# A change to a kernel

A Trainium2 kernel in raw Bass. Each change is traced through the code before it is run; then its result is given, and at the end why.

## The inputs

From the reference program:

~~~python
D_MODEL = 1024
BATCH = 1
SEQ = 256
DEPTH = 1
DEC_BATCH = 1
DEC_SEQ = 64
PAST_LEN = 256
CHUNK = 64
QBLOCK = 128
RMS_EPS = 1e-6
SSM_GROUPS = 32
SSM_GROUP_CH = 16
SSM_WIDTH = SSM_GROUPS * SSM_GROUP_CH
SSM_STATE = 64
DT_MIN = 0.001
DT_MAX = 0.1
MLA_HEADS = 8
QK_NOPE = 64
QK_ROPE = 32
QK_HEAD = QK_NOPE + QK_ROPE
V_HEAD = 64
Q_LORA = 384
KV_LORA = 256
ROPE_BASE = 10000.0
MLA_WIDTH = MLA_HEADS * V_HEAD
MEM_TOKENS = 256
MEM_HEADS = 4
MEM_HEAD = 128
MEM_WIDTH = MEM_HEADS * MEM_HEAD
N_BRANCHES = 3
IN_WIDTH = SSM_WIDTH + Q_LORA + KV_LORA + QK_ROPE + MEM_WIDTH + N_BRANCHES * D_MODEL
N_EXPERT_GROUPS = 4
EXPERTS_PER_GROUP = 8
N_EXPERTS = N_EXPERT_GROUPS * EXPERTS_PER_GROUP
TOP_K_IN_GROUP = 2
EXPERT_FF = 256
kernel_name = "hybrid_s5_mla_memxattn_hiermoe_stream_step"
~~~

The reference program's inputs, by name, type and shape:

~~~text
x_prompt: float32 [1, 256, 1024]
x_sample: float32 [1, 64, 1024]
cache_mla_ckv: float32 [1, 1, 256, 256]
cache_mla_kpe: float32 [1, 1, 256, 32]
cache_ssm_re: float32 [1, 1, 32, 64]
cache_ssm_im: float32 [1, 1, 32, 64]
cache_mem_k: float32 [1, 1, 256, 4, 128]
cache_mem_v: float32 [1, 1, 256, 4, 128]
mem_prompt: float32 [1, 256, 1024]
g_attn: float32 [1, 1024]
w_in: float32 [1, 1024, 4768]
ssm_a_re: float32 [1, 32, 64]
ssm_a_im: float32 [1, 32, 64]
ssm_log_dt: float32 [1, 32]
ssm_b_re: float32 [1, 32, 64, 16]
ssm_b_im: float32 [1, 32, 64, 16]
ssm_c_re: float32 [1, 32, 16, 64]
ssm_c_im: float32 [1, 32, 16, 64]
ssm_d: float32 [1, 512]
w_glu: float32 [1, 512, 2048]
g_qlat: float32 [1, 384]
w_uq: float32 [1, 384, 768]
g_kvlat: float32 [1, 256]
w_ukv: float32 [1, 256, 1024]
g_qn: float32 [1, 96]
g_kn: float32 [1, 96]
w_o_mla: float32 [1, 512, 1024]
g_mem: float32 [1, 1024]
w_mem_kv: float32 [1, 1024, 1024]
g_mqn: float32 [1, 128]
g_mkn: float32 [1, 128]
w_o_mem: float32 [1, 512, 1024]
w_out: float32 [1, 1024, 1024]
g_ffn: float32 [1, 1024]
w_rg: float32 [1, 1024, 4]
b_rg: float32 [1, 4]
w_re: float32 [1, 1024, 32]
b_re: float32 [1, 4, 8]
w_e1: float32 [1, 32, 1024, 256]
w_e3: float32 [1, 32, 1024, 256]
w_e2: float32 [1, 32, 256, 1024]
~~~

## The kernel

This version passes the check below. Parts that the changes do not touch are left out, as marked.

~~~python
import math
from contextlib import ExitStack
import numpy as np
import concourse.bass as bass
from concourse import mybir
F32 = mybir.dt.float32
U32 = mybir.dt.uint32
I32 = mybir.dt.int32
ALU = mybir.AluOpType
ACT = mybir.ActivationFunctionType
AX = mybir.AxisListType
D = 1024
KD = D // 128
SEQ, DEC, PAST, MEMT = 256, 64, 256, 256
TOK = SEQ + DEC
TILES = [(0, 128), (128, 128), (256, 64)]
NT = len(TILES)
G, CH, ST = 32, 16, 64
GP = G // 2
WIN, NWIN = 64, TOK // 64
H, NOPE, ROPE, QK, VH = 8, 64, 32, 96, 64
QL, KVL = 384, 256
MH, MD = 4, 128
EPS = 1e-6
SCALE_MLA = 1.0 / math.sqrt(QK)
SCALE_MEM = 1.0 / math.sqrt(MD)
NEG = -1e30
NG, EPG = 4, 8
NE, FF = NG * EPG, 256
B = 64
NJ = (TOK - 1) // B
NOV = (2 * TOK - NE) // B
# ... lines 33 to 38 left out
DGROUPS = [(0, 3), (3, 3), (6, 2)]
# ... lines 40 to 46 left out
CONST, NCONST = layout([("ident", 128), ("upper", 128), ("ones", 128), ("rope", 3 * 2 * ROPE),
                        ("mask0", 128), ("mask1", 256), ("iotab", B), ("iotablk", NBLK), ("iotae", NE),
                        ("sel_b", 2), ("sel_c", 4), ("valid", NT), ("tokid", NT), ("half", 8)])
def constants():
# ... lines 51 to 58 left out
    inv = (10000.0 ** (-np.arange(ROPE // 2, dtype=np.float32) / (ROPE // 2))).astype(np.float32)
    rope = np.zeros((128, 3, 2, ROPE), np.float32)
# ... lines 61 to 76 left out
    put("half", np.full((128, 8), -0.5))
    return c
CHUNKS = [("u0", KD, 256), ("u1", KD, 256), ("ql", KD, QL), ("kv", KD, KVL + ROPE), ("qm0", KD, 256),
          ("qm1", KD, 256), ("mk0", KD, 256), ("mk1", KD, 256), ("mv0", KD, 256), ("mv1", KD, 256)]
SLOT_OF = [n % 3 for n in range(len(CHUNKS))]
def over_d(name, kt, per_tile, slots):
    CHUNKS.extend((f"{name}{g}", kt, per_tile * nd) for g, (d0, nd) in enumerate(DGROUPS))
    SLOT_OF.extend(slots)
over_d("gateC", KD, 128, (1, 2, 0))
CHUNKS += [("ukv", 2, H * (NOPE + VH)), ("uq", 3, H * QK)]
# ... lines 87 to 97 stand in the diff
MEM_UNITS = [("mem", t, h, 2) for t in range(NT) for h in (0, 2)]
MLA_UNITS = ([("mla", 0, h, 4) for h in (0, 4)] + [("mla", 1, h, 2) for h in (0, 2, 4, 6)]
             + [("mla", 2, h, 1) for h in range(H)])
KQ_UNITS = [("k", j, half) for j in range(5) for half in (0, 1)] + [("q", t, half) for t in range(NT) for half in (0, 1)]
KQ_LAG, KQ_BUFS = 2, 4
RING = 5
def key_blocks(unit):
    kind, t = unit[0], unit[1]
    if kind == "mem":
# ... lines 107 to 120 stand in the diff
    def beat():
        nonlocal beats
        if beats % S5_EVERY == 0:
            out.extend(("turn", q) for q in [next(turns, None)] if q is not None)
        beats += 1
    def fill(n=1):
        for _ in range(n):
            if fills:
                out.append(fills.pop(0))
    def attention(kind, units, order_fill):
        for step, m in attention_order(units):
# ... lines 132 to 135 left out
    fills = [("gateC", d) for d in range(KD)]
    for src in range(2):
# ... lines 138 to 147 left out
    fills = [("outC", d) for d in range(KD)]
# ... lines 149 to 154 left out
    for n in range(len(KQ_UNITS) + KQ_LAG):
        if n < len(KQ_UNITS):
            out.append(("kq", n))
        if n % 2 == 1:
            fill()
        if n >= KQ_LAG:
# ... lines 161 to 167 stand in the diff
        out.append(("outB", d))
        beat()
    out.extend(("turn", q) for q in turns)
    return out
S5_EVERY = 4
MIDDLE = middle()
def emptier(unit):
    if unit[0] in ("mem", "mla"):
        return {"S": "act", "PT": "act", "O": "dve", "OT": "act"}[unit[1]]
    return "dve" if unit[0].startswith("out") else "act"
def units_in_order():
    out = [("par", "act")]
    out += [(("xT", t, g), "act") for t in range(NT) for g in range(2)]
    out += [(("u", m), "act") for m in range(4)]
    out += [((c, t), "act") for c in ("ql", "kv", "qm0", "qm1") for t in range(NT)]
    out += [(("memT", t, g), "act") for t in range(2) for g in range(2)]
    out += [((c, t), "act") for c in ("mk0", "mk1", "mv0", "mv1") for t in range(2)]
# ... lines 185 to 194 stand in the diff
def last_use():
    out = {f"u{n}": ("u", 2 * n + 1) for n in range(2)}
    out |= {c: (c, NT - 1) for c in ("ql", "kv", "qm0", "qm1")}
    out |= {c: (c, 1) for c in ("mk0", "mk1", "mv0", "mv1")}
    out |= {"ukv": ("kq", 9), "uq": ("kq", len(KQ_UNITS) - 1)}
    for g, (d0, nd) in enumerate(DGROUPS):
        for br in "CB":
            out |= {f"gate{br}{g}": (f"gate{br}", d0 + nd - 1), f"out{br}{g}": (f"out{br}", d0 + nd - 1)}
        out |= {f"glu{g}": ("gluv", d0 + nd - 1), f"gateA{g}": ("gateA", d0 + nd - 1), f"wout{g}": ("wout", g, NT - 1)}
# ... lines 204 to 209 left out
NORM_WIDTH = {"x": D, "m": D, "ql": QL, "ck": KVL, "qm": MD, "mk": MD, "kq": QK, "f": D}
NORM_HEADS = {"x": 1, "m": 1, "ql": 1, "ck": 1, "qm": MH, "mk": MH, "kq": 4, "f": 1}
NORMS_BEFORE_S5 = NORM_NO["ql", 0]
def norm_rows(key):
    kind, n = key
# ... lines 215 to 220 left out
class Steps:
    def __init__(self, eng, own):
        self.eng, self.own, self.count = eng, own, {}
    def mark(self, ins, sem=None, by=1):
        sem = self.own if sem is None else sem
        ins.then_inc(sem, by)
        self.count[sem] = self.count.get(sem, 0) + by
        return sem, self.count[sem]
    def after(self, *marks):
        for sem, n in marks:
            self.eng.wait_ge(sem, n)
def build(nc, a, o, scratch):
    ctx = ExitStack()
    with ctx:
        def sem(name):
            return ctx.enter_context(nc.semaphore(name))
        def alloc(stack, name, shape, dt=F32):
            return stack.enter_context(nc.sbuf_tensor(name, shape, dt))
        def width(shape):
            return 4 * int(np.prod(shape[1:]))
        def overlay(stack, *groups):
            out, sizes = {}, [sum(width(s) for _, s in g) for g in groups]
            for n, group in enumerate(groups):
                own = stack if n == len(groups) - 1 else ExitStack()
                for name, shape in group:
                    if name in out:
                        alloc(own, f"{name}_again", shape)
                    else:
                        out[name] = alloc(own, name, shape)
                if n == len(groups) - 1:
                    if sizes[n] < max(sizes):
                        alloc(own, f"pad_{group[0][0]}", [128, (max(sizes) - sizes[n]) // 4])
                else:
                    own.close()
            return out
        v = overlay(ctx, [("X0", [128, NT, D])], [("qT", [128, H, TOK])], [("X", [128, NT, D])])
        X0, qT, X = v["X0"], v["qT"], v["X"]
        cst = alloc(ctx, "cst", [128, NCONST])
        sums = alloc(ctx, "sums", [128, len(NORMS), 4])
        rstd = alloc(ctx, "rstd", [128, len(NORMS), 4])
        means = alloc(ctx, "means", [128, len(NORMS), 4])
        grow = alloc(ctx, "grow", [128, D])
        junk = ctx.enter_context(nc.sbuf_tensor("junk", [128, D], mybir.dt.bfloat16))
        pre = ExitStack()
# ... lines 265 to 272 stand in the diff
        gsmall = alloc(pre, "gsmall", [128, QL + KVL + 2 * QK + 2 * MD])
        s5par = alloc(pre, "s5par", [128, 5, GP])
        s5tmp = alloc(pre, "s5tmp", [128, 24, GP])
        cosT = alloc(pre, "cosT", [128, GP, WIN])
        sinT = alloc(pre, "sinT", [128, GP, WIN])
        wB = alloc(pre, "wB", [128, 2, 4, 128])
        wC = alloc(pre, "wC", [128, 2, 4, 128])
        dskip = alloc(pre, "dskip", [128, 4])
        rotA = alloc(pre, "rotA", [128, 2, TOK])
        rotB = alloc(pre, "rotB", [128, 2, TOK])
        rotC = alloc(pre, "rotC", [128, 2, TOK])
        hS = alloc(pre, "hS", [128, 2, 2, TOK])
        carry = alloc(pre, "carry", [128, 2, 3, 4])
        finals = alloc(pre, "finals", [128, 2, 2, GP])
        soft = alloc(pre, "soft", [128, 4, 3, 4])
        v = overlay(pre, [("Hn", [128, NT, D])],
                    [("bbar", [128, 2, GP, CH]), ("btmp", [128, 4, GP, CH])],
                    [("KQ", [128, KQ_BUFS, 4, QK]), ("ropet", [128, 2, 2, 4, ROPE])],
                    [("gateB", [128, KD, TOK]), ("mtmp", [128, 2, TOK])])
        Hn, bbar, btmp, KQ, ropet, gateB, mtmp = (v[k] for k in ("Hn", "bbar", "btmp", "KQ", "ropet", "gateB", "mtmp"))
        v = overlay(pre, [("s5raw", [GP, 5, 128]), ("dtraw", [GP, 2]), ("braw", [128, 2, GP, CH]),
                          ("bpad", [128, 2, GP, 2, CH]), ("craw", [128, 2, 4, ST]), ("cpad", [128, 2, 4, 2, ST])],
                    [("P", [128, 2, 512]), ("PT", [128, 2, 512]), ("O", [128, NT, 512])])
        s5raw, dtraw, braw, bpad, craw, cpad = (v[k] for k in ("s5raw", "dtraw", "braw", "bpad", "craw", "cpad"))
        P, PT, O = v["P"], v["PT"], v["O"]
        kv = [("mk", [128, 2, 2, 512]), ("mv", [128, 2, 2, 512]), ("qmem", [128, NT, MH * MD])]
        v = overlay(pre, kv + [("mem", [128, 2, D]), ("memT", [128, KD, MEMT])],
# ... lines 300 to 309 stand in the diff
        h2 = alloc(moe, "h2", [128, NT, D])
        h2T = alloc(moe, "h2T", [128, KD, TOK])
        wr = alloc(moe, "wr", [128, KD, NG + NE])
        brow = alloc(moe, "brow", [128, NG + NE])
        E13 = [alloc(moe, f"E13_{i}", [128, 2, KD, FF]) for i in range(4)]
        E2 = [alloc(moe, f"E2_{i}", [128, 2, D]) for i in range(4)]
        xg = alloc(moe, "xg", [B, 2, D])
        xT = alloc(moe, "xT", [128, 2, KD, B])
        tg = alloc(moe, "tg", [128, 2, 2, B])
        ug = alloc(moe, "ug", [128, 2, 2, B])
        hid = alloc(moe, "hid", [128, 2, 2, B])
        yb = alloc(moe, "yb", [B, 2, D])
        lg = alloc(moe, "lg", [128, NT, 40])
        r8 = alloc(moe, "r8", [128, 4, NT, 8])
        i8 = alloc(moe, "i8", [128, 2, NT, 8], U32)
        rs = alloc(moe, "rs", [128, 24, NT])
        ex4 = alloc(moe, "ex4", [128, 3, NT, NG])
        prod = alloc(moe, "prod", [128, NT, EPG, NG])
        Ek = alloc(moe, "Ek", [128, 3, NT, NE])
        rk = alloc(moe, "rk", [128, 8, NT, NE])
        cnt = alloc(moe, "cnt", [128, 6, NE])
        tp = alloc(moe, "tp", [128, 4, NT, NE])
        ohs = alloc(moe, "ohs", [128, 2, NT, B])
        ohb = alloc(moe, "ohb", [128, 4, NT, NBLK])
        idx = alloc(moe, "idx", [B, NBLK], U32)
        idx_ov = alloc(moe, "idx_ov", [B, 2], U32)
        pos = alloc(moe, "pos", [128, 2, NT], U32)
        ovcmp = alloc(moe, "ovcmp", [1, NOV, NE])
        ovf = alloc(moe, "ovf", [1, 2, NOV])
        ovi = alloc(moe, "ovi", [1, NOV + 1], I32)
        rows = alloc(moe, "rows", [128, 2, NT, D])
        PS = ctx.enter_context(nc.psum_tensor("PS", [128, 8, 512], F32))
        BU, YB = 5, 7
        def const(name, rows_=128):
            x, y = CONST[name]
            return cst[0:rows_, x:y]
        ident = const("ident")
        rope = const("rope").rearrange("p (n c d) -> p n c d", n=3, c=2)
        g_ql = gsmall[:, 0:QL]
        g_kv = gsmall[:, QL:QL + KVL]
        o1 = QL + KVL
        g_qn, g_kn = gsmall[:, o1:o1 + QK], gsmall[:, o1 + QK:o1 + 2 * QK]
        g_mq, g_mk = gsmall[:, o1 + 2 * QK:o1 + 2 * QK + MD], gsmall[:, o1 + 2 * QK + MD:]
        names = """x_loaded params_loaded const_loaded gains_loaded mem_loaded s5_loaded cache_loaded
            gffn_loaded router_loaded psum_full emptied_act emptied_dve sums_ready rstd_ready h_ready mem_ready
            s5_raw_ready s5_scaled s5_mag_ready s5_reduced s5_sin_ready s5_den s5_rden s5_tables s5_padded
            bu_full bu_free h_state y_full y_skipped y_square y_inner y_tanh z_ready finals_copied finals_full
            finals_out ql_ready ck_ready qm_ready mk_ready scores_max kq_ready merged h2_ready
# ... lines 358 to 360 left out
            stored pe_passed pool_passed act_step dve_step pool_step dve_moe ov_half""".split()
        s = {n: sem(n) for n in names}
        chunk_loaded = [sem(f"chunk_loaded{i}") for i in range(WSLOTS)]
        expert_loaded = [sem(f"expert_loaded{i}") for i in range(4)]
        def bank(key):
            return PS[:, UNIT_NO[key] % RING, :]
        def emptied_at(n):
            who = UNITS[n][1]
            return s["emptied_" + who], sum(1 for _, w in UNITS[:n + 1] if w == who)
        def chunk(name, kt, cols):
            return W[SLOT_OF[CHUNK_NO[name]]][:, 0:kt * cols].rearrange("p (k n) -> p k n", k=kt)
        def chunk_view(name):
            _, kt, cols = CHUNKS[CHUNK_NO[name]]
            return chunk(name, kt, cols)
        def chunk_source(name):
            w_in = a["w_in"][0].rearrange("(p k) n -> p k n", k=KD)
            w_mem = a["w_mem_kv"][0].rearrange("(p k) n -> p k n", k=KD)
            dst = chunk_view(name)
            cols = CHUNKS[CHUNK_NO[name]][2]
            first = {"u0": C_U, "u1": C_U + 256, "ql": C_QL, "kv": C_KV, "qm0": C_QM, "qm1": C_QM + 256}
            if name in first:
                return [(dst, w_in[:, :, first[name]:first[name] + cols])]
            if name[:2] in ("mk", "mv"):
                c = (512 if name[1] == "v" else 0) + 256 * int(name[2])
                return [(dst, w_mem[:, :, c:c + cols])]
# ... lines 386 to 389 left out
            d0, nd = DGROUPS[int(name[-1])]
# ... lines 391 to 404 left out
        def chunk_loaded_at(name):
            n = CHUNK_NO[name]
            return chunk_loaded[SLOT_OF[n]], 16 * sum(DMAS_OF[m] for m in range(n + 1) if SLOT_OF[m] == SLOT_OF[n])
# ... lines 408 to 413 left out
        def _(sp):
            st = Steps(sp, None)
            stored = []
            def store(dst, src):
                stored.append(st.mark(sp.dma_start(dst, src), s["stored"], 16))
            def load_chunk(n):
                if FORMER[n] is not None:
                    sp.wait_ge(s["psum_full"], UNIT_NO[LAST_USE[CHUNKS[FORMER[n]][0]]] + 1)
                for dst, src in chunk_source(CHUNKS[n][0]):
                    sp.dma_start(dst, src).then_inc(chunk_loaded[SLOT_OF[n]], 16)
# ... lines 424 to 427 left out
            sp.dma_start(grow[:], a["g_attn"][0].partition_broadcast(128)).then_inc(s["gains_loaded"], 16)
# ... lines 429 to 448 left out
            for dst, name in ((g_ql, "g_qlat"), (g_kv, "g_kvlat"), (g_qn, "g_qn"), (g_kn, "g_kn"), (g_mq, "g_mqn"), (g_mk, "g_mkn")):
                sp.dma_start(dst, a[name][0].partition_broadcast(128)).then_inc(s["gains_loaded"], 16)
            for n in range(2):
                r = slice(128 * n, 128 * n + 128)
                sp.dma_start(ckv[:, 2 + n, 0:KVL], a["cache_mla_ckv"][0][0][r, :]).then_inc(s["cache_loaded"], 16)
                sp.dma_start(ckv[:, 2 + n, KVL:], a["cache_mla_kpe"][0][0][r, :]).then_inc(s["cache_loaded"], 16)
# ... lines 455 to 459 left out
            for n in range(3, CHUNK_NO["mv1"] + 1):
                load_chunk(n)
            for t, (f, n) in enumerate(TILES):
                sp.wait_ge(s["ck_ready"], t + 1)
                j = KEY_OF_TILE[t]
                store(o["ckv_p"][f:f + n, :] if t < 2 else o["ckv_s"], ckv[0:n, j, 0:KVL])
                store(o["kpe_p"][f:f + n, :] if t < 2 else o["kpe_s"], ckv[0:n, j, KVL:])
            for t in range(2):
# ... lines 468 to 474 stand in the diff
                sp.dma_start(X[0:n, t, :], xp[f:f + n, :] if t < 2 else xs).then_inc(s["x_loaded"], 16)
            sp.wait_ge(s["h_ready"], NT)
            sp.dma_start(grow[:], a["g_ffn"][0].partition_broadcast(128)).then_inc(s["gffn_loaded"], 16)
# ... lines 478 to 484 stand in the diff
            st.after(stored[-1])
            sp.dma_start(wr[:, :, 0:NG], a["w_rg"][0].rearrange("(p k) n -> p k n", k=KD)).then_inc(s["router_loaded"], 16)
            sp.dma_start(wr[:, :, NG:], a["w_re"][0].rearrange("(p k) n -> p k n", k=KD)).then_inc(s["router_loaded"], 16)
            sp.dma_start(brow[:, 0:NG], a["b_rg"][0].partition_broadcast(128)).then_inc(s["router_loaded"], 16)
            sp.dma_start(brow[:, NG:], a["b_re"][0].rearrange("g e -> (g e)").partition_broadcast(128)).then_inc(s["router_loaded"], 16)
            def load_expert(u, e):
                for n in range(2):
# ... lines 492 to 495 left out
            for t, (f, n) in enumerate(TILES):
                sp.wait_ge(s["h2_ready"], t + 1)
                sp.dma_start(scratch["h2"][f:f + n, :], h2[0:n, t, :]).then_inc(s["h2_stored"], 16)
# ... lines 499 to 527 left out
            for t, (f, n) in enumerate(TILES):
                sp.wait_ge(s["out_ready"], t + 1)
                store(o["y_p"][f:f + n, :] if t < 2 else o["y_s"], X[0:n, t, :])
            st.after(stored[-1])
        @block.tensor
        def _(pe):
            mm = nc.tensor.matmul
            def begin(key):
                n = UNIT_NO[key]
                if n >= RING:
                    pe.wait_ge(*emptied_at(n - RING))
                return bank(key)
            def end(ins):
                ins.then_inc(s["psum_full"], 1)
            def use(name):
                sem_, value = chunk_loaded_at(name)
                pe.wait_ge(sem_, value)
                return chunk_view(name)
            def emptied(key):
                pe.wait_ge(*emptied_at(UNIT_NO[key]))
# ... lines 548 to 560 left out
            def feature_major(key, w, cols, rhs, kt):
                out = begin(key)
                for k in range(kt):
                    ins = mm(out[:, 0:TOK], w[:, k, cols:cols + 128], rhs[:, k, :], start=(k == 0), stop=(k == kt - 1))
                end(ins)
            def token_major(key, w, c0, cols, lhs, f, n, kt):
                out = begin(key)
                for k in range(kt):
                    ins = mm(out[0:n, 0:cols], lhs[:, k, f:f + n], w[:, k, c0:c0 + cols], start=(k == 0), stop=(k == kt - 1))
                end(ins)
# ... lines 571 to 680 left out
            def query_latents(t):
# ... lines 682 to 684 left out
                for k in range(3):
                    ins = nc.tensor.transpose(out[:, n * k:n * k + n], qlat[0:n, t, 128 * k:128 * k + 128], ident[0:n, 0:n])
                end(ins)
            def key_latents(j):
# ... lines 689 to 694 left out
                for k in range(2):
                    ins = nc.tensor.transpose(out[:, n * k:n * k + n], ckv[0:n, j, 128 * k:128 * k + 128], ident[0:n, 0:n])
                end(ins)
            def latents_up(m):
                what, j, half = KQ_UNITS[m]
                if m == 0:
                    emptied(("ckT", 4))
                if what == "k":
                    f, n = KEYS[j]
                    token_major(("kq", m), use("ukv"), 512 * half, 512, ckT, f, n, 2)
                else:
                    f, n = TILES[j]
                    token_major(("kq", m), use("uq"), 384 * half, 384, qlT, f, n, 3)
# ... lines 708 to 715 left out
            def branch(kind, d):
                g = min(d // 3, 2)
                col = 128 * (d - DGROUPS[g][0])
                if kind.startswith("gate"):
                    feature_major((kind, d), use(f"{kind}{g}"), col, hT, KD)
                else:
                    if d == 0:
                        emptied(("mem" if kind == "outC" else "mla", "OT", NT - 1))
                    feature_major((kind, d), use(f"{kind}{g}"), col, oTmem if kind == "outC" else oTmla, 4)
            run = {"turn": s5_turn, "mkT": memory_keys, "qmT": memory_queries, "qlT": query_latents, "ckT": key_latents,
                   "kq": latents_up, "kqT": heads_transposed}
            for kind, *which in MIDDLE:
                if kind in ("mem", "mla"):
                    attention(kind, MEM_UNITS if kind == "mem" else MLA_UNITS, *which)
                elif kind in run:
                    run[kind](*which)
                else:
                    branch(kind, *which)
            s5_y(GP - 1)
            pe.wait_ge(s["finals_copied"], GP)
            pe.wait_ge(s["bu_free"], GP)
            for n in range(4):
                ins = nc.tensor.transpose(PS[0:GP, BU, 128 * n:128 * n + 128], finals[:, n // 2, n % 2, :], ident)
            ins.then_inc(s["finals_full"], 1)
            pe.wait_ge(s["z_ready"], 4)
            for g, (d0, nd) in enumerate(DGROUPS):
                for d in range(d0, d0 + nd):
# ... lines 743 to 764 stand in the diff
                for t2 in range(t):
                    mm(out[:, NE * t:NE * t + NE], const("ones"), Ek[:, 2, t2, :], start=(t2 == 0), stop=False)
                mm(out[:, NE * t:NE * t + NE], const("upper"), Ek[:, 2, t, :], start=(t == 0), stop=True)
            for t in range(NT):
# ... lines 769 to 771 left out
            out = begin("table")
# ... lines 773 to 776 left out
            pe.wait_ge(s["emptied_dve"], sum(1 for _, w in UNITS if w == "dve"))
# ... lines 778 to 842 left out
        def _(act):
# ... lines 844 to 846 left out
            def full(key):
                act.wait_ge(s["psum_full"], UNIT_NO[key] + 1)
                return bank(key)
            def empty(dst, src, func=ACT.Copy, **kw):
                return st.mark(fn(dst, src, func, **kw), s["emptied_act"])
# ... lines 852 to 883 left out
            fn(s5tmp[:, 6, :], s5tmp[:, 4, :], ACT.Sin, scale=0.5).then_inc(s["s5_sin_ready"], 1)
# ... lines 885 to 904 left out
            for n in range(4):
                dst = wB[:, n] if n < 2 else wC[:, n - 2]
# ... lines 907 to 912 left out
            def attention(kind, units, step, m):
                unit0, oT = (0, oTmem) if kind == "mem" else (len(MEM_UNITS), oTmla)
                if step == "OT":
                    f, n = TILES[m]
                    empty(oT[:, :, f:f + n], full((kind, "OT", m))[:, 0:4 * n].rearrange("p (j n) -> p j n", j=4))
                    return
                _, t, h0, nh = units[m]
                n = TILES[t][1]
                kb = key_blocks(units[m])
                nk = sum(kb)
                if step == "S":
                    src = full((kind, "S", m))
                    act.wait_ge(s["scores_max"], unit0 + m + 1)
                    w = (unit0 + m) % 4
                    scale = 1.0 if kind == "mla" and t < 2 else SCALE_MEM if kind == "mem" else SCALE_MLA
                    for h in range(nh):
                        ins = fn(P[0:n, m % 2, nk * h:nk * h + nk], src[0:n, nk * h:nk * h + nk], ACT.Exp,
                                 bias=soft[0:n, w, 0, h:h + 1], scale=scale, accum_out=soft[0:n, w, 1, h:h + 1])
                        st.mark(ins, s["emptied_act"] if h == nh - 1 else None)
                elif step == "PT":
                    src = full((kind, "PT", m))
                    if kb[-1] == 128:
                        empty(PT[:, m % 2, 0:n * nh * len(kb)], src[:, 0:n * nh * len(kb)])
                    else:
                        whole = n * (len(kb) - 1)
                        st.mark(fn(PT[:, m % 2, 0:whole], src[:, 0:whole], ACT.Copy))
                        empty(PT[0:kb[-1], m % 2, whole:whole + n], src[0:kb[-1], whole:whole + n])
            def query_latents(t):
                f, n = TILES[t]
                if t == 0:
                    act.wait_ge(s["stored"], 16 * 10)
                empty(qlT[:, :, f:f + n], full(("qlT", t))[:, 0:3 * n].rearrange("p (k n) -> p k n", k=3))
            def key_latents(j):
                f, n = KEYS[j]
                empty(ckT[:, :, f:f + n], full(("ckT", j))[:, 0:2 * n].rearrange("p (k n) -> p k n", k=2))
            def latents_up(m):
                what, j, half = KQ_UNITS[m]
                src = full(("kq", m))
                dst = KQ[:, m % KQ_BUFS]
                if what == "k":
                    n = KEYS[j][1]
                    view = src[0:n, :].rearrange("p (h d) -> p h d", h=4)
                    m1 = st.mark(fn(dst[0:n, :, 0:NOPE], view[:, :, 0:NOPE], ACT.Copy))
                    m2 = st.mark(fn(dst[0:n, :, NOPE:], ckv[0:n, j, None, KVL:].broadcast_to([n, 4, ROPE]), ACT.Copy))
                    empty(V[0:n, j, 256 * half:256 * half + 256].rearrange("p (h d) -> p h d", h=4), view[:, :, NOPE:])
                    sumsq(("kq", m), [dst[0:n, h, :] for h in range(4)], m1, m2)
                else:
                    n = TILES[j][1]
                    m1 = empty(dst[0:n].rearrange("p h d -> p (h d)"), src[0:n, 0:4 * QK])
                    sumsq(("kq", m), [dst[0:n, h, :] for h in range(4)], m1)
            def heads_transposed(m):
                what, j, half = KQ_UNITS[m]
                f, n = KEYS[j] if what == "k" else TILES[j]
                dst = kT if what == "k" else qT
                if (what, j, half) == ("q", 0, 0):
                    act.wait_ge(s["y_filled"], 16 * len(FILLS))
                empty(dst[0:QK, 4 * half:4 * half + 4, f:f + n],
                      full(("kqT", m))[0:QK, 0:4 * n].rearrange("p (h n) -> p h n", h=4))
            run = {"mkT": memory_keys, "qmT": memory_queries, "qlT": query_latents, "ckT": key_latents,
                   "kq": latents_up, "kqT": heads_transposed}
            for kind, *which in MIDDLE:
                if kind in ("mem", "mla"):
                    attention(kind, MEM_UNITS if kind == "mem" else MLA_UNITS, *which)
# ... lines 976 to 982 stand in the diff
            for t in range(4):
                act.wait_ge(s["y_skipped"], t + 1)
                fn(gelu[:, t, :], uT[:, t, :], ACT.Square).then_inc(s["y_square"], 1)
            for t in range(4):
                act.wait_ge(s["y_inner"], t + 1)
                fn(gelu[:, t, :], gelu[:, t, :], ACT.Tanh, scale=math.sqrt(2 / math.pi)).then_inc(s["y_tanh"], 1)
            for d in range(KD):
# ... lines 990 to 1002 stand in the diff
            fn(ex4[:, 1], ex4[:, 0], ACT.Exp).then_inc(s["logits_exp"], 1)
            act.wait_ge(s["logits_in"], 2)
            fn(rs[:, 5, :], rs[:, 4, :], ACT.Exp).then_inc(s["logits_exp"], 1)
            def x_copy(par, e, first):
# ... lines 1007 to 1010 left out
            def gate(par, e, first):
# ... lines 1012 to 1014 left out
                fn(tg[:, par].rearrange("p j n -> p (j n)"), PS[:, 2 + par, 0:2 * B], ACT.Tanh, scale=0.5)\
# ... lines 1016 to 1036 left out
            with act.Fori(0, NOV) as i:
                with act.If(i < blocks):
# ... lines 1039 to 1041 left out
                    fn(tg[:, 0].rearrange("p j n -> p (j n)"), PS[:, 2, 0:2 * B], ACT.Tanh, scale=0.5).then_inc(s["ov_tanh"], 1)
# ... lines 1043 to 1047 left out
        def _(dve):
            st = Steps(dve, s["dve_step"])
            V_ = nc.vector
            def full(key):
                dve.wait_ge(s["psum_full"], UNIT_NO[key] + 1)
                return bank(key)
            def link(ins, sem_=None):
                st.after(st.mark(ins, sem_))
            def norm(key):
                dve.wait_ge(s["rstd_ready"], NORM_NO[key] + 1)
                return rstd[0:norm_rows(key), NORM_NO[key], 0:NORM_HEADS[key[0]]]
            def scaled_rows(dst, src, r, gain, ready):
# ... lines 1060 to 1069 stand in the diff
            gmem = memT[:, 0:4, :].rearrange("p k n -> p (k n)")
            dve.wait_ge(s["mem_loaded"], 16 * 3)
            for t in range(2):
                scaled_rows(mem[:, t, :], mem[:, t, :], norm(("m", t)), gmem, s["mem_ready"])
            dve.wait_ge(s["s5_den"], 1)
            V_.reciprocal(s5tmp[:, 11, :], s5tmp[:, 10, :]).then_inc(s["s5_rden"], 1)
            for t, (f, n) in enumerate(TILES):
                scaled_rows(qlat[0:n, t, :], qlat[0:n, t, :], norm(("ql", t)), g_ql[0:n], s["ql_ready"])
            for t, (f, n) in enumerate(TILES):
                c = ckv[0:n, KEY_OF_TILE[t], 0:KVL]
                scaled_rows(c, c, norm(("ck", t)), g_kv[0:n], s["ck_ready"])
# ... lines 1081 to 1084 left out
            def s5_turn(q):
                def win(x):
                    return x.rearrange("p (w j) -> p w j", j=WIN)
                cb = cosT[:, q, None, :].broadcast_to([128, NWIN, WIN])
                sb_ = sinT[:, q, None, :].broadcast_to([128, NWIN, WIN])
# ... lines 1090 to 1092 left out
                re, im = PS[:, BU, 0:TOK], PS[:, BU + 1, 0:TOK]
# ... lines 1094 to 1097 left out
                st.after(m2)
                m5 = st.mark(V_.tensor_tensor(rotA[:, 0], rotA[:, 0], rotB[:, 0], ALU.add))
                st.after(m4, m3)
                m6 = st.mark(V_.tensor_tensor(rotA[:, 1], rotA[:, 1], rotB[:, 1], ALU.subtract))
                mag = s5tmp[:, 2, q:q + 1].broadcast_to([128, WIN])
# ... lines 1103 to 1105 left out
                st.after(m6)
                last = [scan(0, 0, 0.0), scan(0, 1, 0.0)]
                sample = [scan(NWIN - 1, c, s5par[:, 2 + c, q:q + 1]) for c in range(2)]
                for w in range(1, NWIN - 1):
# ... lines 1110 to 1112 left out
                    st.after(last[1])
                    m7 = st.mark(V_.tensor_scalar(cr[:, 0:2], rotB[:, :, end].rearrange("p c o -> p (c o)"), c64, None, ALU.mult))
                    st.after(m7)
                    st.mark(V_.scalar_tensor_tensor(cr[:, 2:3], rotB[:, 1, end], n64, cr[:, 0:1], ALU.mult, ALU.add))
                    m8 = st.mark(V_.scalar_tensor_tensor(cr[:, 3:4], rotB[:, 0, end], s64, cr[:, 1:2], ALU.mult, ALU.add))
                    st.after(m8)
                    last = [scan(w, c, cr[:, 2 + c:3 + c]) for c in range(2)]
                st.after(last[1])
                dst = hS[:, q % 2]
# ... lines 1122 to 1127 left out
                st.after(m2)
                m5 = st.mark(V_.tensor_tensor(dst[:, 0], rotA[:, 0], rotC[:, 0], ALU.subtract))
# ... lines 1130 to 1140 left out
            def attention(kind, units, step, m):
# ... lines 1142 to 1148 left out
                if step == "S":
                    src = full((kind, "S", m))[0:n, 0:nh * nk]
                    heads = src.rearrange("p (h k) -> p h k", h=nh)
                    if kind == "mla" and t < 2:
                        mask = const(f"mask{t}")[0:n, None, :].broadcast_to([n, nh, nk])
                        link(V_.scalar_tensor_tensor(heads, heads, SCALE_MLA, mask, ALU.mult, ALU.add))
                        V_.tensor_reduce(w[:, 0, 0:nh], heads, AX.X, ALU.max, negate=True).then_inc(s["scores_max"], 1)
                    else:
                        link(V_.tensor_reduce(w[:, 0, 0:nh], heads, AX.X, ALU.max, negate=True))
                        V_.tensor_scalar(w[:, 0, 0:nh], w[:, 0, 0:nh], SCALE_MEM if kind == "mem" else SCALE_MLA, None, ALU.mult)\
                            .then_inc(s["scores_max"], 1)
                else:
                    dv = MD if kind == "mem" else VH
                    src = full((kind, "O", m))[0:n, 0:nh * dv].rearrange("p (h d) -> p h d", h=nh)
                    link(V_.reciprocal(w[:, 2, 0:nh], w[:, 1, 0:nh]))
                    st.mark(V_.tensor_tensor(O[0:n, t, dv * h0:dv * (h0 + nh)].rearrange("p (h d) -> p h d", h=nh), src,
                                             w[:, 2, 0:nh, None].broadcast_to([n, nh, dv]), ALU.mult), s["emptied_dve"])
            def heads_up(m):
# ... lines 1167 to 1172 left out
                hr = ROPE // 2
                a_, b_ = ropet[0:n, m % 2, 0], ropet[0:n, m % 2, 1]
                cos_, sin_ = rope[0:n, where, 0, None, :], rope[0:n, where, 1, None, :]
                st.mark(V_.tensor_tensor(a_, r, cos_.broadcast_to([n, 4, ROPE]), ALU.mult))
                st.mark(V_.tensor_tensor(b_[:, :, 0:hr], r[:, :, hr:], sin_[:, :, 0:hr].broadcast_to([n, 4, hr]), ALU.mult))
                link(V_.tensor_tensor(b_[:, :, hr:], r[:, :, 0:hr], sin_[:, :, hr:].broadcast_to([n, 4, hr]), ALU.mult))
                V_.tensor_tensor(r, a_, b_, ALU.add).then_inc(s["kq_ready"], 1)
            def gated(kind, d):
                src = full((kind, d))[:, 0:TOK]
                if kind == "outC":
                    dve.wait_ge(*emptied_at(UNIT_NO["gateC", d]))
                    link(V_.scalar_tensor_tensor(mergedT[:, d, :], mergedT[:, d, :], 1.0, src, ALU.add, ALU.mult), s["emptied_dve"])
                else:
                    dve.wait_ge(*emptied_at(UNIT_NO["gateB", d]))
                    m = mtmp[:, d % 2, :]
                    link(V_.scalar_tensor_tensor(m, gateB[:, d, :], 1.0, src, ALU.add, ALU.mult), s["emptied_dve"])
                    st.mark(V_.tensor_tensor(mergedT[:, d, :], mergedT[:, d, :], m, ALU.add))
            for kind, *which in MIDDLE:
                if kind in ("mem", "mla"):
                    attention(kind, MEM_UNITS if kind == "mem" else MLA_UNITS, *which)
                elif kind == "turn":
                    s5_turn(*which)
                elif kind == "kq":
                    heads_up(*which)
                elif kind.startswith("out"):
                    gated(kind, *which)
            y_skip(3)
            for t in range(4):
                dve.wait_ge(s["y_square"], t + 1)
                link(V_.tensor_scalar(gelu[:, t, :], gelu[:, t, :], 0.044715, 1.0, ALU.mult, ALU.add))
                V_.tensor_tensor(gelu[:, t, :], gelu[:, t, :], uT[:, t, :], ALU.mult).then_inc(s["y_inner"], 1)
            for t in range(4):
                dve.wait_ge(s["y_tanh"], t + 1)
                link(V_.tensor_scalar(gelu[:, t, :], gelu[:, t, :], 0.5, 0.5, ALU.mult, ALU.add))
                V_.tensor_tensor(uT[:, t, :], gelu[:, t, :], uT[:, t, :], ALU.mult).then_inc(s["z_ready"], 1)
            for d in range(KD):
                src = full(("gluv", d))[:, 0:TOK]
# ... lines 1210 to 1233 stand in the diff
            for t in range(NT):
                st.mark(V_.max_index(i8[:, 0, t, :], r8[:, 0, t, :], lg[:, t, 0:8]))
            V_.tensor_tensor(ex4[:, 0], lg[:, :, 0:NG], r8[:, 0, :, 0:1].broadcast_to([128, NT, NG]), ALU.subtract)\
                .then_inc(s["logits_in"], 1)
            st.after((s["dve_step"], st.count[s["dve_step"]]))
            link(V_.tensor_copy(rs[:, 0, :], i8[:, 0, :, 0]))
            link(V_.tensor_tensor(ex4[:, 2], const("iotae")[:, None, 0:NG].broadcast_to([128, NT, NG]),
                                  rs[:, 0, :, None].broadcast_to([128, NT, NG]), ALU.is_equal))
            link(V_.tensor_tensor(prod[:], lg[:, :, 8:40].rearrange("p t (g e) -> p t e g", g=NG),
                                  ex4[:, 2, :, None, :].broadcast_to([128, NT, EPG, NG]), ALU.mult))
            link(V_.tensor_reduce(r8[:, 1], prod[:], AX.X, ALU.add))
            for t in range(NT):
                st.mark(V_.max(r8[:, 2, t, :], r8[:, 1, t, :]))
            st.after((s["dve_step"], st.count[s["dve_step"]]))
# ... lines 1248 to 1250 left out
            st.after((s["dve_step"], st.count[s["dve_step"]]))
            for k in range(2):
                st.mark(V_.tensor_copy(rs[:, 1 + k, :], i8[:, 1, :, k]))
            st.after((s["dve_step"], st.count[s["dve_step"]]))
            iotae = const("iotae")[:, None, :].broadcast_to([128, NT, NE])
            def spread(x, m):
                return x[:, :, None].broadcast_to([128, NT, m])
            def row(x):
                return x[:, None, :].broadcast_to([128, NT, NE])
# ... lines 1260 to 1265 left out
            link(V_.tensor_reduce(rs[:, 8, :], ex4[:, 1], AX.X, ALU.add))
# ... lines 1267 to 1271 left out
            src = full("rank")
# ... lines 1273 to 1275 left out
            link(V_.tensor_copy(n_, src[:, NT * NE:NT * NE + NE]), s["emptied_dve"])
# ... lines 1277 to 1290 left out
            for k in range(2):
                link(V_.tensor_tensor(tp[:, 2 * k], Ek[:, k], R, ALU.mult))
                link(V_.tensor_reduce(rs[:, 12 + k, :], tp[:, 2 * k], AX.X, ALU.add))
# ... lines 1294 to 1312 left out
            link(V_.tensor_copy(idx[:], full("table")[0:B, 0:NBLK]), s["emptied_dve"])
# ... lines 1314 to 1356 left out
        def _(pool):
            st = Steps(pool, s["pool_step"])
            g_ = nc.gpsimd
            def link(ins, sem_=None):
                st.after(st.mark(ins, sem_))
            def norms(first, last):
                for n in range(first, last):
                    key = NORMS[n]
                    rows_, heads = norm_rows(key), NORM_HEADS[key[0]]
# ... lines 1366 to 1373 left out
            pool.wait_ge(*emptied_at(UNIT_NO["par"]))
# ... lines 1375 to 1411 left out
            pool.wait_ge(s["psum_full"], UNIT_NO["xT", NT - 1, 1] + 1)
# ... lines 1413 to 1487 left out
    scratch = {"h2": nc.dram_tensor("h2_rows", (TOK, D), F32, kind="Internal").ap(),
               "y": nc.dram_tensor("expert_rows", (NBLK * B, D), F32, kind="Internal").ap()}
# ... lines 1490 to 1492 left out
~~~

## The check

Each version is built for the chip and then run in the instruction-level simulator with its race detector on. The run must end, and the outputs must be finite and agree with the reference within bounds. A version can fail by a data race, a semaphore race, a deadlock, NaN or inf, wrong values, a read of memory that it has not written, or a refusal by the build. The simulator fills memory that was never written with NaN and refuses most reads of bytes that still belong to an earlier tile.

## Change 1, to the kernel above

~~~diff
--- before.py
+++ after.py
@@ -87,11 +87,10 @@
 SLOT_OF += [1, 2]
 over_d("outC", 4, 128, (0, 0, 0))
 over_d("gateB", KD, 128, (1, 2, 0))
+over_d("gateA", KD, 128, (1, 2, 0))
 over_d("outB", 4, 128, (1, 2, 0))
-for g, (d0, nd) in enumerate(DGROUPS):
-    CHUNKS += [(f"glu{g}", 4, 256 * nd), (f"gateA{g}", KD, 128 * nd)]
-CHUNKS += [(f"wout{g}", KD, 128 * nd) for g, (d0, nd) in enumerate(DGROUPS)]
-SLOT_OF += [(n + 1) % 3 for n in range(9)]
+over_d("glu", 4, 256, (1, 2, 0))
+over_d("wout", KD, 128, (1, 2, 0))
 CHUNK_NO = {c[0]: n for n, c in enumerate(CHUNKS)}
 WSLOTS, WSLOT = 3, 3072
 FORMER = [max((m for m in range(n) if SLOT_OF[m] == SLOT_OF[n]), default=None) for n in range(len(CHUNKS))]
@@ -107,14 +106,15 @@
         return [128, 128]
     return [[128], [128, 128], [128, 128, 64]][t]
 def attention_order(units):
-    for n in range(len(units) + 1):
+    for n in range(len(units) + 2):
         if n < len(units):
             yield "S", n
-        if n >= 1:
+        if 1 <= n <= len(units):
             yield "PT", n - 1
-            yield "O", n - 1
-            if n == len(units) or units[n][1] != units[n - 1][1]:
-                yield "OT", units[n - 1][1]
+        if n >= 2:
+            yield "O", n - 2
+            if n - 1 == len(units) or units[n - 1][1] != units[n - 2][1]:
+                yield "OT", units[n - 2][1]
 def middle():
     out, fills, turns = [], [], iter(range(GP))
     beats = 0
@@ -161,7 +161,7 @@
             out.append(("kqT", n - KQ_LAG))
         beat()
     fill(KD)
-    fills = [("gateB", d) for d in range(KD)]
+    fills = [("gateB", d) for d in range(KD)] + [("gateA", d) for d in range(KD)]
     attention("mla", MLA_UNITS, 1)
     fill(KD)
     for d in range(KD):
@@ -185,10 +185,13 @@
     out += [(("s5T", n), "act") for n in range(4)]
     out += [(step, emptier(step)) for step in MIDDLE if step[0] != "turn"]
     for d in range(KD):
-        out += [(("glug", d), "act"), (("gluv", d), "dve"), (("gateA", d), "act")]
-    out += [(("wout", g, t), "dve") for g in range(3) for t in range(NT)]
-    out += [(("h2T", t, g), "act") for t in range(NT) for g in range(2)]
-    out += [(("route", t), "dve") for t in range(NT)] + [("rank", "dve"), ("table", "dve")]
+        out += [(("glug", d), "act"), (("gluv", d), "dve")]
+    for t in range(NT + 1):
+        if t < NT:
+            out += [(("wout", g, t), "dve") for g in range(3)]
+        if t > 0:
+            out += [(("h2T", t - 1, g), "act") for g in range(2)] + [(("route", t - 1), "dve")]
+    out += [("rank", "dve"), ("table", "dve")]
     return out
 UNITS = units_in_order()
 UNIT_NO = {k: n for n, (k, _) in enumerate(UNITS)}
@@ -265,8 +268,8 @@
         hT = alloc(pre, "hT", [128, KD, TOK])
         mergedT = alloc(pre, "mergedT", [128, KD, TOK])
         uT = alloc(pre, "uT", [128, 4, TOK])
-        qlat = alloc(pre, "qlat", [128, NT, QL])
-        ckv = alloc(pre, "ckv", [128, 5, KVL + ROPE])
+        v = overlay(pre, [("qlat", [128, NT, QL]), ("ckv", [128, 5, KVL + ROPE])], [("gateA", [128, KD, TOK])])
+        qlat, ckv, gateA = v["qlat"], v["ckv"], v["gateA"]
         oTmem = alloc(pre, "oTmem", [128, 4, TOK])
         oTmla = alloc(pre, "oTmla", [128, 4, TOK])
         W = [alloc(pre, f"W{i}", [128, WSLOT]) for i in range(WSLOTS)]
@@ -300,10 +303,10 @@
                     kv + [("mkT", [128, 2, MH, MEMT]), ("qmT", [128, MH, TOK])],
                     [("ckT", [128, 2, 576]), ("qlT", [128, 3, TOK]), ("V", [128, 5, 512]),
                      ("kT", [128, H, 576])],
-                    [("gelu", [128, 4, TOK]), ("finrow", [GP, 4, 128]), ("sig", [128, 2, TOK]), ("gsig", [128, 2, TOK])])
+                    [("gelu", [128, 4, TOK]), ("finrow", [GP, 4, 128]), ("gsig", [128, 2, TOK])])
         mem, memT, mk, mv, qmem, mkT, qmT = (v[k] for k in ("mem", "memT", "mk", "mv", "qmem", "mkT", "qmT"))
         ckT, qlT, V, kT = (v[k] for k in ("ckT", "qlT", "V", "kT"))
-        gelu, finrow, sig, gsig = (v[k] for k in ("gelu", "finrow", "sig", "gsig"))
+        gelu, finrow, gsig = (v[k] for k in ("gelu", "finrow", "gsig"))
         pre.close()
         moe = ExitStack()
         ctx.enter_context(moe)
@@ -468,7 +471,7 @@
                 sp.wait_ge(s["mk_ready"], t + 1)
                 store(o["mem_k"][128 * t:128 * t + 128, :], mk[:, 0, t, :])
                 store(o["mem_v"][128 * t:128 * t + 128, :], mv[:, 0, t, :])
-            for n in range(CHUNK_NO["gateC0"], CHUNK_NO["gateA0"]):
+            for n in range(CHUNK_NO["gateC0"], CHUNK_NO["glu0"]):
                 load_chunk(n)
             sp.wait_ge(s["psum_full"], UNIT_NO["mla", "S", len(MLA_UNITS) - 1] + 1)
             for t, (f, n) in enumerate(TILES):
@@ -478,7 +481,7 @@
             sp.wait_ge(s["finals_out"], 1)
             for n, name in enumerate(("sre_p", "sim_p", "sre_s", "sim_s")):
                 store(o[name], finrow[:, n, :])
-            for n in range(CHUNK_NO["gateA0"], len(CHUNKS)):
+            for n in range(CHUNK_NO["glu0"], len(CHUNKS)):
                 load_chunk(n)
             sp.wait_ge(s["y_filled"], 16 * len(FILLS))
             sp.wait_ge(s["psum_full"], UNIT_NO["wout", 2, NT - 1] + 1)
@@ -743,22 +746,25 @@
                     w = use(f"glu{g}")
                     feature_major(("glug", d), w, 128 * (nd + d - d0), uT, 4)
                     feature_major(("gluv", d), w, 128 * (d - d0), uT, 4)
-                    feature_major(("gateA", d), use(f"gateA{g}"), 128 * (d - d0), hT, KD)
             pe.wait_ge(s["merged"], KD)
-            for g, (d0, nd) in enumerate(DGROUPS):
-                for t, (f, n) in enumerate(TILES):
-                    token_major(("wout", g, t), use(f"wout{g}"), 0, 128 * nd, mergedT, f, n, KD)
-            for t, (f, n) in enumerate(TILES):
+            def route(t):
+                f, n = TILES[t]
                 pe.wait_ge(s["h2_ready"], t + 1)
                 for g in range(2):
                     out = begin(("h2T", t, g))
                     for k in range(4):
                         ins = nc.tensor.transpose(out[:, k * n:k * n + n], h2[0:n, t, 4 * g + k::KD], ident[0:n, 0:n])
                     end(ins)
-            emptied(("h2T", NT - 1, 1))
-            pe.wait_ge(s["router_loaded"], 64)
-            for t, (f, n) in enumerate(TILES):
+                emptied(("h2T", t, 1))
+                if t == 0:
+                    pe.wait_ge(s["router_loaded"], 64)
                 token_major(("route", t), wr, 0, NG + NE, h2T, f, n, KD)
+            for t, (f, n) in enumerate(TILES):
+                for g, (d0, nd) in enumerate(DGROUPS):
+                    token_major(("wout", g, t), use(f"wout{g}"), 0, 128 * nd, mergedT, f, n, KD)
+                if t > 0:
+                    route(t - 1)
+            route(NT - 1)
             pe.wait_ge(s["onehot_ready"], 1)
             out = begin("rank")
             for t in range(NT):
@@ -976,7 +982,9 @@
                 elif kind in run:
                     run[kind](*which)
                 elif kind.startswith("gate"):
-                    dst = mergedT if kind == "gateC" else gateB
+                    if (kind, which[0]) == ("gateA", 0):
+                        act.wait_ge(s["stored"], 16 * 10)
+                    dst = {"A": gateA, "B": gateB, "C": mergedT}[kind[-1]]
                     empty(dst[:, which[0], :], full((kind, which[0]))[:, 0:TOK], ACT.Tanh, scale=0.5)
             act.wait_ge(s["finals_full"], 1)
             st.mark(fn(finrow[:].rearrange("q n p -> q (n p)"), PS[0:GP, BU, :], ACT.Copy), s["finals_out"])
@@ -990,13 +998,10 @@
                 src = full(("glug", d))
                 if d >= 2:
                     act.wait_ge(*emptied_at(UNIT_NO["gluv", d - 2]))
-                    act.wait_ge(s["merged"], d - 1)
                 empty(gsig[:, d % 2, :], src[:, 0:TOK], ACT.Tanh, scale=0.5)
-                empty(sig[:, d % 2, :], full(("gateA", d))[:, 0:TOK], ACT.Tanh, scale=0.5)
             for t, (f, n) in enumerate(TILES):
                 act.wait_ge(*emptied_at(UNIT_NO["wout", 2, t]))
                 sumsq(("f", t), [X[0:n, t, :]])
-            for t, (f, n) in enumerate(TILES):
                 for g in range(2):
                     empty(h2T[:, 4 * g:4 * g + 4, f:f + n], full(("h2T", t, g))[:, 0:4 * n].rearrange("p (k n) -> p k n", k=4))
             act.wait_ge(s["logits_in"], 1)
@@ -1060,10 +1065,12 @@
                 V_.scalar_tensor_tensor(dst, src, r, gain, ALU.mult, ALU.mult).then_inc(ready, 1)
             def scaled_heads(rows_, key, heads, gain, ready):
                 n = norm_rows(key)
-                d = gain.shape[1]
                 r = norm(key)
-                link(V_.tensor_tensor(rows_, rows_, r[:, :, None].broadcast_to([n, heads, d]), ALU.mult))
-                return V_.tensor_tensor(rows_, rows_, gain[0:n, None, :].broadcast_to([n, heads, d]), ALU.mult)
+                for h in range(heads):
+                    ins = V_.scalar_tensor_tensor(rows_[:, h, :], rows_[:, h, :], r[:, h:h + 1], gain[0:n], ALU.mult, ALU.mult)
+                    if h < heads - 1:
+                        st.mark(ins)
+                return ins
             dve.wait_ge(s["gains_loaded"], 16 * 7)
             for t, (f, n) in enumerate(TILES):
                 scaled_rows(Hn[0:n, t, :], X0[0:n, t, :], norm(("x", t)), grow[0:n, :], s["h_ready"])
@@ -1210,24 +1217,34 @@
                 dve.wait_ge(*emptied_at(UNIT_NO["glug", d]))
                 m = mtmp[:, d % 2, :]
                 link(V_.scalar_tensor_tensor(m, gsig[:, d % 2, :], 1.0, src, ALU.add, ALU.mult), s["emptied_dve"])
-                dve.wait_ge(*emptied_at(UNIT_NO["gateA", d]))
-                link(V_.scalar_tensor_tensor(m, sig[:, d % 2, :], 1.0, m, ALU.add, ALU.mult))
+                if d == 0:
+                    dve.wait_ge(*emptied_at(UNIT_NO["gateA", KD - 1]))
+                link(V_.scalar_tensor_tensor(m, gateA[:, d, :], 1.0, m, ALU.add, ALU.mult))
                 V_.scalar_tensor_tensor(mergedT[:, d, :], m, 0.5, mergedT[:, d, :], ALU.mult, ALU.add).then_inc(s["merged"], 1)
             dve.wait_ge(s["x_loaded"], 16 * 2 * NT)
-            for g, (d0, nd) in enumerate(DGROUPS):
-                for t, (f, n) in enumerate(TILES):
-                    src = full(("wout", g, t))[0:n, 0:128 * nd]
-                    x = X[0:n, t, 128 * d0:128 * (d0 + nd)]
-                    st.mark(V_.scalar_tensor_tensor(x, src, 0.5, x, ALU.mult, ALU.add), s["emptied_dve"])
             dve.wait_ge(s["gffn_loaded"], 16)
-            for t, (f, n) in enumerate(TILES):
-                scaled_rows(h2[0:n, t, :], X[0:n, t, :], norm(("f", t)), grow[0:n, :], s["h2_ready"])
             link(V_.memset(lg[:], NEG))
-            dve.wait_ge(s["router_loaded"], 16 * 4)
-            for t, (f, n) in enumerate(TILES):
-                src = full(("route", t))
-                st.mark(V_.tensor_tensor(lg[0:n, t, 0:NG], src[0:n, 0:NG], brow[0:n, 0:NG], ALU.add))
-                link(V_.tensor_tensor(lg[0:n, t, 8:40], src[0:n, NG:NG + NE], brow[0:n, NG:], ALU.add), s["emptied_dve"])
+            for t in range(NT + 1):
+                if t < NT:
+                    n = TILES[t][1]
+                    for g, (d0, nd) in enumerate(DGROUPS):
+                        src = full(("wout", g, t))[0:n, 0:128 * nd]
+                        x = X[0:n, t, 128 * d0:128 * (d0 + nd)]
+                        st.mark(V_.scalar_tensor_tensor(x, src, 0.5, x, ALU.mult, ALU.add), s["emptied_dve"])
+                        if g == 0 and t > 0:
+                            n1 = TILES[t - 1][1]
+                            scaled_rows(h2[0:n1, t - 1, :], X[0:n1, t - 1, :], norm(("f", t - 1)), grow[0:n1, :], s["h2_ready"])
+                else:
+                    n1 = TILES[t - 1][1]
+                    scaled_rows(h2[0:n1, t - 1, :], X[0:n1, t - 1, :], norm(("f", t - 1)), grow[0:n1, :], s["h2_ready"])
+                if t > 0:
+                    n1 = TILES[t - 1][1]
+                    if t == 1:
+                        dve.wait_ge(s["router_loaded"], 16 * 4)
+                    src = full(("route", t - 1))
+                    st.mark(V_.tensor_tensor(lg[0:n1, t - 1, 0:NG], src[0:n1, 0:NG], brow[0:n1, 0:NG], ALU.add))
+                    st.mark(V_.tensor_tensor(lg[0:n1, t - 1, 8:40], src[0:n1, NG:NG + NE], brow[0:n1, NG:], ALU.add), s["emptied_dve"])
+            st.after((s["emptied_dve"], st.count[s["emptied_dve"]]))
             for t in range(NT):
                 st.mark(V_.max(r8[:, 0, t, :], lg[:, t, 0:8]))
             st.after((s["dve_step"], st.count[s["dve_step"]]))
~~~

### Trace

1. Hunks in order.
- Chunk table: `gateA` moves before `outB`; `glu` and `wout` follow with slots (1, 2, 0).
- `attention_order`: "O" lags "S" by two instead of one.
- `middle`: the last `fills` list has 8 gateB plus 8 gateA.
- `units_in_order`: gateA leaves the glu loop; wout becomes tile-major, with h2T and route of tile t-1 after wout of tile t.
- Allocation: `gateA` overlays `qlat`/`ckv`; `sig` goes.
- SP: the chunk range splits at `glu0`; the waits after it are context.
- PE: `route(t)` interleaves with wout and takes the `router_loaded` wait at t == 0.
- ACT: gateA is evacuated in the middle phase behind `stored` >= 160; the h2T copies interleave with `sumsq`.
- DVE: `scaled_heads` becomes one op per head; the gate reads `gateA`; the tail interleaves, and `lg` is cleared earlier.

2. Chunk sizes. `over_d("glu", 4, 256, ...)` gives 4 × 768 = 3072 columns for g = 0, and `wout` gives 8 × 384 = 3072; both equal `WSLOT`. The load ranges gateC0 to glu0 and glu0 to the end cover each chunk once. Closed by `FORMER`, which recomputes from `SLOT_OF`.

3. Attention lag. First trips: n=0 S0; n=1 S1, PT0; n=2 S2, PT1, O0; middle n=5 S5, PT4, O3. With L units, n=L gives PT(L-1), O(L-2), and n=L+1 gives O(L-1) and the last OT. Does S2 overwrite P[0] while PT0 reads it? ACT writes P[0] only after `full((kind, "S", 2))`, and PE issued PT0 before S2; matmuls complete in program order. PT[0] for PT2 is written after PT2 is full, issued at n=3, while its old reader O0 was issued at n=2. `soft` rotates by 4, so O(n-2) still has its own slot. Safe.

4. Are all 16 fills emitted? The body that calls `fill` within `attention` is left out; `fill(KD)` afterwards drains up to 8. There are 14 MLA units. The printed lines do not settle the count, and nothing in them shows a shortage.

5. `gateA` over `qlat`/`ckv`. Sizes: 4608 + 5760 = 10368 bytes against 10240, so a pad is added. The first ACT write waits for `stored` >= 160: three tiles give 6 stores of ckv/kpe, and two memory tiles give 4, so 10 × 16 = 160 and every store has landed. PE read `qlat` and `ckv` in qlT/ckT transposes, earlier on its own queue than the gateA matmuls. ACT's `ckv` reads into KQ feed the kq norm and kqT transposes, which PE consumed before the gateA units. No open hazard here.

6. `scaled_heads`. Each op scales its own head by `r[:, h:h + 1]` and `gain[0:n]`, both [n, 1] and [n, d] in SBUF; heads are disjoint. The last op's increment stands in for the earlier ones; VectorE is one in-order queue, and each DVE op drains before the next starts. No new operand kind arises: `scaled_rows` uses the same form.

7. Early `lg` clear. Moe offset of `lg` is about 145680, which lands in the last bytes of `O` in the pre region. `O` was last read by the mla OT transposes, and DVE passed the outB units that PE issued after them. It is ordered.

8. Tail, PE side. By hand: t=0 does wout(0..2, 0); t=1 does wout(0..2, 1) and then `route(0)`; t=2 does wout(0..2, 2) and then `route(1)`; last `route(2)`. Inside `route(0)`: `if t == 0: pe.wait_ge(s["router_loaded"], 64)`. So PE needs 64 before it issues any wout of tile 2.

9. Who raises `router_loaded`? SP: `wr[:, :, 0:NG]`, `wr[:, :, NG:]`, `brow[:, 0:NG]`, `brow[:, NG:]`, each +16, total 64, exactly the PE and DVE values. What stands before these on SP? The context line `sp.wait_ge(s["psum_full"], UNIT_NO["wout", 2, NT - 1] + 1)`, then `st.after(stored[-1])`. The diff leaves that wait in place.

10. Does the new unit order move that wait's target? Let wout(0,0) be unit b. Tile 0 takes b..b+2, wout of tile 1 b+3..b+5, h2T(0,·) b+6 and b+7, route(0) b+8, wout of tile 2 b+9..b+11. `UNIT_NO["wout", 2, 2]` + 1 = b+12. Each unit's `end` adds one to `psum_full`, in PE order. When PE stops in `route(0)` after the two h2T units, `psum_full` is b+8, four short of b+12.

11. Could anything else break it? DVE reaches its own `router_loaded` >= 64 at t == 1, after the wout adds for tile 1 and h2 of tile 0. It increments neither semaphore. ACT has copied h2T(0,·) and waits for wout(2,1) and beyond. No printed line outside SP increments `router_loaded`. SP waits for PE's b+12, and PE waits for SP's 64: a cycle. In the old order all wout units preceded h2T, so SP's wait was met before PE asked for the router.

12. A second fault, later in the stream. `h2` and `h2T` start where `hT` and `mergedT` stood, if the stack allocator reuses the base upward: `h2T` at 12288, `mergedT` at 10240. Then h2T[k, c] falls on mergedT[k+1, c+192], so columns 64..127 of tile 0 cover mergedT columns 256..319, which wout of tile 2 still has to read. ACT's copy is ordered before that read by `emptied(("h2T", t, 1))`, so it would not be a race. PE never gets there.

13. Weighing: the cycle between SP and PE holds on every schedule, since both waits sit on in-order streams with no other producer. It precedes the `mergedT` overwrite's effect. The forecast is that the run stops with PE in `route(0)` and SP ahead of the router loads.

Verdict before the run: it deadlocks (chance of passing: 3 in 100).

### Result

The version deadlocked.

~~~text
DeadlockException: Deadlock detected!
simulate(): machine quiescent with 9 timeline(s) still parked — deadlock:
  Core 0: PE waits for SP, SP waits for PE.
  The program has branches, so an instruction said to be still to come may never run.
  Core 0: PE is stuck at I-1856 (EventSemaphore, just before kernel.py:572): router_loaded (Sem108) is 0 and must be >= 64. SP I-187 (DMACopy, kernel.py:489) would add 16, but comes 1 instruction after I-186, where SP is stuck; 3 more instructions would add to it.
  Core 0: SP is stuck at I-186 (EventSemaphore, just before kernel.py:489): psum_full (Sem109) is 216 and must be >= 220. PE I-1864 (Matmult, kernel.py:572) would add 1, but comes 8 instructions after I-1856, where PE is stuck; 11 more instructions would add to it.
  Core 0: PL is stuck at I-5292 (TensorScalarPtr, kernel.py:1384): sums_ready (Sem112) is 34 and must be >= 35. ACT I-3181 (Activation, kernel.py:867) would add 1, but comes 3 instructions after I-3176, where ACT is stuck.
  Core 0: DVE is stuck at I-4714 (EventSemaphore, just before kernel.py:1245): router_loaded (Sem108) is 0 and must be >= 64. SP I-187 (DMACopy, kernel.py:489) would add 16, but comes 1 instruction after I-186, where SP is stuck; 3 more instructions would add to it.
  Core 0: ACT is stuck at I-3176 (Activation, kernel.py:857): psum_ful
~~~

## Trying a fix

Steps 9 and 10 found this cycle: PE at I-1856 lacks `router_loaded` 64; SP at I-186 has `psum_full` 216 of 220, the four units b+8 to b+11. Step 12's overwrite of `mergedT` by `h2T` is mended too: `yb`, written later, takes the conflicting bytes.

~~~diff
--- before.py
+++ after.py
@@ -312,4 +312,5 @@
         ctx.enter_context(moe)
         h2 = alloc(moe, "h2", [128, NT, D])
+        yb = alloc(moe, "yb", [B, 2, D])
         h2T = alloc(moe, "h2T", [128, KD, TOK])
         wr = alloc(moe, "wr", [128, KD, NG + NE])
@@ -322,5 +323,4 @@
         ug = alloc(moe, "ug", [128, 2, 2, B])
         hid = alloc(moe, "hid", [128, 2, 2, B])
-        yb = alloc(moe, "yb", [B, 2, D])
         lg = alloc(moe, "lg", [128, NT, 40])
         r8 = alloc(moe, "r8", [128, 4, NT, 8])
@@ -485,5 +485,5 @@
                 load_chunk(n)
             sp.wait_ge(s["y_filled"], 16 * len(FILLS))
-            sp.wait_ge(s["psum_full"], UNIT_NO["wout", 2, NT - 1] + 1)
+            sp.wait_ge(s["psum_full"], UNIT_NO["wout", 2, 0] + 1)
             st.after(stored[-1])
             sp.dma_start(wr[:, :, 0:NG], a["w_rg"][0].rearrange("(p k) n -> p k n", k=KD)).then_inc(s["router_loaded"], 16)
@@ -491,4 +491,5 @@
             sp.dma_start(brow[:, 0:NG], a["b_rg"][0].partition_broadcast(128)).then_inc(s["router_loaded"], 16)
             sp.dma_start(brow[:, NG:], a["b_re"][0].rearrange("g e -> (g e)").partition_broadcast(128)).then_inc(s["router_loaded"], 16)
+            sp.wait_ge(s["psum_full"], UNIT_NO["wout", 2, NT - 1] + 1)
             def load_expert(u, e):
                 for n in range(2):
~~~

SP can load the router after `wout` (2, 0), which follows `merged`, while expert loads still wait for the last `wout`. `yb` fills 12288 to 20480, so `h2T`, `wr` and `brow` end at 32016, over dead `uT` and `gateA`; `lg` stays at about 145680 and the space total is unchanged. The expert buffers and `xg` to `hid` shift by 8192 bytes, and an early write to one of them in a left-out line is the main risk. Passing is likely. Chance of passing: 82 in 100.

The patched version passed the check.

The pass confirms that the patched version ends with right values; it was not run on a chip. The two waits cure the cycle: router loads need only `wout` (2, 0), and expert loads keep their old wait. Nothing of the change is given up. The move of `yb` keeps `h2T` off `mergedT` by the offsets, but no run tested that hunk alone. The forecast's early write in a left-out line was a guess, and no such fault appeared.

## Why change 1 failed

The rule comes from the code: an in-order stream stopped at a `wait_ge` cannot issue what stands after it, so two streams whose counts have no other producer must not each stand in front of the other's increment. In the kernel before the change all wout units preceded h2T, which met SP's wait first. A chip would hang too, since the Trainium skill's hang page names an unsatisfiable set of semaphore waits as a cause (not run).

The trace in hindsight. The forecast was right; steps 8 to 10 decided it.

Step 11 is false in "waits for wout(2,1) and beyond": DVE had already added all three wout units of tile 1, and ACT is stuck on `psum_full`, likely in `full(("h2T", 1, 0))`.

Step 6 is false in "each DVE op drains before the next starts": the skill says a next op that is not held starts earlier.

Step 12's overlap recounts correctly: `h2T` starts 512 floats past `mergedT`, so columns 64..127 meet 256..319. No run showed it alone. The patched version does not have it: `yb` fills 12288 to 20480, and `h2T` starts where `mergedT` ends.

Step 4's fill count rested on left-out lines.

To carry over. When units are reordered on one engine, recheck every wait elsewhere whose count depends on that order, such as one that names a unit by `UNIT_NO`, and ask whether the engine producing that count now first needs, directly or through another engine, something issued after that wait.
